# A change to a kernel

A Trainium2 kernel in Tile. Each change is traced through the code before it is run; then its result is given, and at the end why.

## The inputs

From the reference program:

~~~python
D_MODEL = 1024
BATCH = 1
SEQ = 1024
DEPTH = 1
DEC_BATCH = 8
DEC_SEQ = 1
PAST_LEN = 512
PAGE_SIZE = 128
D_MIX = D_MODEL
HEAD_DIM = 64
D_NSA = D_MIX // 2
N_HEADS = D_NSA // HEAD_DIM
N_KV = 2
GROUP = N_HEADS // N_KV
D_KV = 2 * N_KV * HEAD_DIM
CMP_BLOCK = 64
N_SELECT = 16
WINDOW = 512
Q_BLOCK = 64
D_POOL = D_MIX // 4
POOL_WINDOWS = (2, 4, 8, 16)
N_POOL_GROUPS = 4
POOL_GROUP_DIM = D_POOL // N_POOL_GROUPS
POOL_MAX = 16
D_GMLP = D_MIX - D_NSA - D_POOL
N_GMLP_GROUPS = 4
GMLP_GROUP_DIM = D_GMLP // N_GMLP_GROUPS
CHUNK = 128
D_IN = 2 * D_NSA + 3 * D_KV + 3 * N_HEADS + 2 * D_POOL + 3 * D_GMLP
EPS = 1e-6
NEG_INF = -1e30
SEL_FORCED = 1e4
SEL_INVALID = -1e4
kernel_name = 'hymba_nsa_pool_gmlp_step'
_first_inputs = setup_inputs
_narrow_inputs = setup_inputs
~~~

The reference program's inputs, by name, type and shape:

~~~text
x_prompt: float32 [1, 1024, 1024]
x_sample: float32 [8, 1, 1024]
cache_kv_cmp: float32 [1, 40, 128, 2, 2, 64]
cache_kv_sel: float32 [1, 40, 128, 2, 2, 64]
cache_kv_win: float32 [1, 8, 512, 2, 2, 64]
state_pool: float32 [1, 8, 15, 256]
page_table: int32 [8, 4]
norm_pre: float32 [1, 1024]
w_in: float32 [1, 1024, 3096]
cmp_pe: float32 [1, 2, 64, 64]
cmp_w1: float32 [1, 2, 64, 64]
cmp_w2: float32 [1, 2, 64, 64]
pool_w: float32 [1, 4, 64, 64]
pool_scale: float32 [1, 256]
gmlp_norm: float32 [1, 256]
gmlp_ws: float32 [1, 4, 128, 128]
gmlp_bs: float32 [1, 4, 128]
w_out: float32 [1, 1024, 1024]
norm_post: float32 [1, 1024]
~~~

## The kernel

This version passes the check below. Parts that the changes do not touch are left out, as marked.

~~~python
from contextlib import ExitStack
from inspect import isgeneratorfunction
import numpy as np
import concourse.bass as bass
import concourse.tile as tile
from concourse import mybir
from concourse._compat import with_exitstack
F32 = mybir.dt.float32
F16 = mybir.dt.float16
I32 = mybir.dt.int32
AF = mybir.ActivationFunctionType
ALU = mybir.AluOpType
AX = mybir.AxisListType
NT = 1032
CH = 344
NEG = -1e30
EPS = 1e-6
SLOTS = [(k, g) for g in range(4) for k in range(2)]
(G_KSK, G_KWK, G_KSV, G_KWV, G_Q, G_KCK, G_KCV, G_ZC0, G_U0, G_ZC1, G_U1,
 G_PIN0, G_ZB0, G_PIN1, G_ZB1, G_V0, G_ZA) = (0, 1, 2, 3, 4, 8, 9, 10, 11, 12, 13, 14, 15, 16, 17, 18, 19)
CP = {}
CT = {}
CE = {}
CD = {}
def _lay(table, items):
    o = 0
    for name, n in items:
        table[name] = (o, n)
        o += n
    return o
NCT = _lay(CT, [("ts", 1024), ("tw", 640)])
NCP = _lay(CP, [("tc", 128), ("mc", 128), ("sl", 8), ("bm", 8),
                ("cnt", 32), ("qsc", 4)])
# ... lines 34 to 40 stand in the diff
    nc = tc.nc
    V, S, G, Y = nc.vector, nc.scalar, nc.gpsimd, nc.sync
    PS = bass.MemoryType.PSUM
    fp = ctx.enter_context(tc.tile_pool(name="fp", bufs=2, space=PS))
    sp = ctx.enter_context(tc.tile_pool(name="sp", bufs=2, space=PS))
    op = ctx.enter_context(tc.tile_pool(name="op", bufs=2, space=PS))
    C = tc.alloc_tile_pool(name="C", bufs=1, side="left")
    W = tc.alloc_tile_pool(name="W", bufs=1, side="left")
    X = tc.alloc_tile_pool(name="X", bufs=1, side="left")
    RW = tc.alloc_tile_pool(name="RW", bufs=1, side="right")
    D = tc.alloc_tile_pool(name="D", bufs=1, side="right")
    ctx.enter_context(tc.manual_schedule())
    def mm(out, l, r, st, en):
        nc.tensor.matmul(out, lhsT=l, rhs=r, start=st, stop=en)
    bg = []
    posts = []
    hold = {}
    def bg_step():
        for g in list(bg):
            try:
                next(g)
            except StopIteration:
                bg.remove(g)
    def run_post(p):
        r = p() if p is not None else None
        if r is not None:
            bg.append(r)
            if not isgeneratorfunction(p):
                return
            try:
                next(r)
            except StopIteration:
                bg.remove(r)
    def flush():
        while posts:
            run_post(posts.pop(0))
    def need(*keys):
        n = 0
        while any(k not in hold for k in keys):
            flush()
            bg_step()
            n += 1
            assert n < 60, keys
    live = [0]
    now = [0.0]
    pool = [0.0]
    def later(us):
        pool[0] = max(pool[0], now[0]) + us
        return pool[0]
    def until(t):
        while now[0] < t:
            yield
    def busy(n=1):
        return "attn" in hold and live[0] + n > 5
    def grab(n=1):
        live[0] += n
    def wait(*keys):
        while any(k not in hold for k in keys):
            yield 0, None
    def settle():
        n = 0
        flush()
        while bg:
            bg_step()
            flush()
            n += 1
            assert n < 60
    def chunk(gen):
        r = next(gen, None)
        if r is None:
            return None
        flush()
        if r[1] is not None:
            posts.append(r[1])
        now[0] += r[0]
        return r[0]
    def drain(gen):
        while chunk(gen) is not None:
            pass
    cpt = C.tile([128, NCP], F32, name="cpt")
# ... lines 121 to 172 left out
        return W.tile(shape or [128, NT], dt, tag="t32", name=name, bufs=5)
# ... lines 174 to 191 left out
    def split_w(gi):
        raw = raws.pop(gi)
# ... lines 194 to 220 left out
    def sq_x(k):
        x = xraw.pop(k)
# ... lines 223 to 248 left out
    def nxt_load():
        if dloads:
            kind, b = dloads.pop(0)
# ... lines 252 to 318 left out
    p2 = op.tile([128, 512], F32, tag="o", name="p2")
    pq = op.tile([128, 512], F32, tag="o", name="pq")
    for k in range(4):
        t_mms(p2[:, :CH], ws2, 0, k, k == 0, False)
# ... lines 323 to 336 left out
    for k in range(4, 8):
        t_mms(p2[:, :CH], ws2, 0, k, False, k == 7)
# ... lines 339 to 380 left out
    order = [G_KSV, G_KWV, G_V0, "vg", G_Q, G_Q + 1, G_Q + 2, G_Q + 3, G_KCK, G_KCV,
             G_ZA, G_ZA + 1, G_ZA + 2, G_ZA + 3,
             G_ZC0, G_U0, G_ZC1, G_U1, G_PIN1, G_ZB1, G_PIN0, G_ZB0]
# ... lines 384 to 390 left out
    def tgroup(gi, scale, post, pre=None):
        while busy(2):
            yield 0, None
        grab()
        prefetch(gi)
        ws = wsp[gi]
        t = t32(f"t{gi}")
        for c in range(3):
            if c == 0 and pre is not None:
                evac(t, pre, c, scale)
                continue
            ps = fp.tile([128, 512], F32, tag="f", name=f"ps{gi}_{c}")[:, :CH]
            for k in range(8):
                t_mms(ps, ws, c, k, k == 0, k == 7)
            def done(c=c, ps=ps):
                evac(t, ps, c, scale)
                if c == 2:
                    return post(t)
            yield 3.5, done
# ... lines 410 to 430 left out
    def prep(kind, b):
        x = draw.pop((kind, b))
# ... lines 433 to 436 left out
    def dec_cmp():
# ... lines 438 to 441 left out
        for b in range(8):
# ... lines 443 to 446 left out
            hl = chl.pop(("c", b))
# ... lines 448 to 499 left out
    def cmp_attn(bt):
        yield from wait("kvc", "invg")
        while busy(3):
            yield 0, None
        grab(2)
        ps = fp.tile([128, 512], F32, tag="f", name=f"sc{bt}")
        for t4 in range(4):
            i = bt * 4 + t4
            for s in range(8):
                o = ps[:, t4 * 128 + s * 16:t4 * 128 + s * 16 + 16]
                mm(o, qa[:, i, s], kca[:, 0, s % 2], True, False)
                mm(o, qa[:, i, s], kca[:, 1, s % 2], False, True)
        def done():
            B4 = [128, 4, 8, 16]
            t = t32(f"ct{bt}", B4)
            tab = ccp("tc").rearrange("p (i n) -> p i n", n=16)[:, bt * 4:bt * 4 + 4]
            mk = ccp("mc").rearrange("p (i n) -> p i n", n=16)[:, bt * 4:bt * 4 + 4]
            tf = t.rearrange("p i s n -> p (i s) n")
            m = W.tile([128, 32], F32, tag="cm", name=f"cm{bt}", bufs=1)
            m3 = m.rearrange("p (i s) -> p i s", s=8)
            mb = m.unsqueeze(2).to_broadcast([128, 32, 16])
            V.tensor_tensor(t, ps.rearrange("p (i s n) -> p i s n", s=8, n=16),
                            tab.unsqueeze(2).to_broadcast(B4), ALU.add)
            yield
            V.tensor_reduce(m, tf, AX.X, ALU.max)
            V.tensor_tensor(tf, tf, mb, ALU.subtract)
            tq = t.rearrange("p i s n -> p i (s n)")
            V.tensor_tensor(t, t, ccp("sl").unsqueeze(1).unsqueeze(3).to_broadcast(B4), ALU.mult)
            S.activation(tq, tq, AF.Exp)
            yield
            V.tensor_tensor(t, t, mk.unsqueeze(2).to_broadcast(B4), ALU.mult)
            V.tensor_reduce(m, tf, AX.X, ALU.add)
            V.tensor_scalar(m, m, 1e-30, None, ALU.max)
            V.tensor_tensor(m3, m3, invg[:, bt * 4:bt * 4 + 4, :, 0], ALU.mult)
            V.reciprocal(m, m)
            V.tensor_tensor(tf, tf, mb, ALU.mult)
            hl = t32(f"chl{bt}", [128, 2, 512], F16)
            tt = t.rearrange("p i s n -> p (i s n)")
            S.activation(hl[:, 0], tt, AF.Copy)
            yield
            V.tensor_tensor(hl[:, 1], tt, hl[:, 0], ALU.subtract)
            Y.dma_start_transpose(out=pct[:, bt * 8:bt * 8 + 8], in_=hl.rearrange("p h c -> p (h c)"))
            hold[f"pct{bt}"] = 1
            grab(-2)
        yield 1.7, done
# ... lines 545 to 584 left out
    def dec_k():
        st = sp.tile([128, 2, 8, 4, 16], F32, tag="s", name="st")
        for b in range(8):
# ... lines 588 to 591 left out
            hl = chl.pop(("k", b))
# ... lines 593 to 607 left out
    def dec_soft():
# ... lines 609 to 638 left out
        s2 = sp.tile([128, 1024], F32, tag="s", name="s2")
        for br in range(2):
            o = s2[br * 64:br * 64 + 64, 512:520]
# ... lines 642 to 644 left out
        for j in range(4):
            nc.tensor.transpose(s2[:, j * 128:j * 128 + 128], sts[:, j].rearrange("p b h -> p (b h)"), cce("ident"))
        def done_b():
            pd = D.tile([128, 640], F32, tag="th", name="pd", bufs=1)
            V.tensor_tensor_reduce(pd[:, 0:520], s2[:, 0:520], cce("td"), cce("nsl"), 3e38, ALU.add, ALU.min,
# ... lines 650 to 684 left out
    def dec_v():
# ... lines 686 to 688 left out
        for b in range(8):
            if b < 7:
                prep("v", b + 1)
            hl = chl.pop(("v", b))
            if b == 0:
# ... lines 694 to 697 left out
                p2 = pcd[:, 0]
                mm(od[:, 0], vcd[:, 0], p2, False, False)
                mm(od[:, 0], vcd[0:64, 1], p2[0:64], False, False)
# ... lines 701 to 780 left out
    def vnorm():
        big = yza_t.pop("v")
# ... lines 783 to 805 left out
    def zagroup(c):
# ... lines 807 to 825 left out
        yield from half(1)
# ... lines 827 to 830 left out
            V.scalar_tensor_tensor(zt[:, 0], ps[:, 0:8], 1.0 / 64, R[:, 1024:NT], ALU.mult, ALU.mult)
            S.activation(zt[:, 1], zt[:, 0], AF.Tanh, scale=0.5)
            yield
            V.scalar_tensor_tensor(yzd[:, c], zt[:, 1], 1.0, zt[:, 0], ALU.add, ALU.mult)
            hold[f"zd{c}"] = 1
        yield 0.65, done_d
        yield from half(0)
    def dec_mix():
        need("zd0", "zd1", "zd2", "zd3")
        t = yzd
        for k in range(2):
            a = k * 64
            V.tensor_tensor(t[a:a + 64], oda[a:a + 64].rearrange("p (b k g) -> p k g b", k=2, g=4)[:, k],
                            yzd[a:a + 64], ALU.mult)
        V.tensor_scalar(t, t, 2.0 ** -11, None, ALU.mult)
        hilo(md[:, 0], md[:, 1], t)
        yield 0, None
    def post_silu(nm):
        def f(t):
            while busy():
                yield
            grab()
            y = t32(f"y{nm}")
            S.activation(y, t, AF.Tanh, scale=0.5)
            yield
            if nm[1] == "b":
                V.scalar_tensor_tensor(y, y, 1.0, t, ALU.add, ALU.mult)
            else:
                G.tensor_scalar(y, y, 1.0, None, ALU.add)
                G.tensor_tensor(y, y, t, ALU.mult)
                yield from until(later(4.0))
            grab(-1)
            yield
            hold[nm] = y
        return f
    def post_u(f2):
        def f(t):
            while f"zc{f2}" not in hold:
                yield
            G.tensor_tensor(t, t, hold.pop(f"zc{f2}"), ALU.mult)
            grab(-1)
            yield from until(later(2.3))
            hold[f"w{f2}"] = t
        return f
    def gmlp(f2):
        yield from wait("vn", f"w{f2}")
        while busy():
            yield 0, None
        grab()
        yc = t32(f"yc{f2}")
        def fin():
            V.tensor_scalar(yc[:, 1024:NT], vnd[:, f2], ccd("ws0")[:, f2:f2 + 1], ccd("bs0")[:, f2:f2 + 1],
                            ALU.mult, ALU.add)
            G.tensor_tensor(yc, yc, hold.pop(f"w{f2}"), ALU.mult)
            grab(-1)
            yield from until(later(2.3))
            yield
            S.activation(mxg[:, f2, 0], yc, AF.Copy)
            G.tensor_tensor(mxg[:, f2, 1], yc, mxg[:, f2, 0], ALU.subtract)
            grab(-1)
            yield from until(later(3.3))
            hold[f"mxg{f2}"] = 1
        for h in range(2):
            ps = fp.tile([128, 4, 128], F32, tag="f", name=f"gp{f2}{h}")
            for n4 in range(4):
                n = h * 4 + n4
                for g2 in range(2):
                    g = f2 * 2 + g2
                    o = ps[g2 * 64:g2 * 64 + 64, n4]
                    l0, l1 = vnh[:, 0, n, g * 64:g * 64 + 64], vnh[:, 1, n, g * 64:g * 64 + 64]
                    w0, w1 = wst[:, 0, g * 128:g * 128 + 128], wst[:, 1, g * 128:g * 128 + 128]
                    mm(o, l0, w0, True, False)
                    mm(o, l1, w0, False, False)
                    mm(o, l0, w1, False, True)
            def done(h=h, ps=ps):
                y4 = yc[:, h * 512:h * 512 + 512].rearrange("p (n i) -> p n i", i=128)
                V.scalar_tensor_tensor(y4, ps, 1.0 / 64, bst[:, f2].unsqueeze(1).to_broadcast([128, 4, 128]),
                                       ALU.mult, ALU.add)
                if h == 1:
                    return fin()
# ... lines 911 to 918 stand in the diff
            dsh = W.tile([128, 8, 16], F32, tag="dsh", name=f"dsh{f2}", bufs=1)
            Y.dma_start(dsh[:, :, 0:15], A["stT"][f2])
            G.dma_start(A["o_pp"][f2], t[:, 1009:1024])
            for h in range(2):
                while busy():
                    yield
                grab()
                ab = t32(f"ab{f2}{h}", [128, 2, 528])
                a, b = ab[:, 0], ab[:, 1]
                if h == 0:
                    G.memset(ab[:, :, 0:16], 0.0)
                    G.tensor_copy(a[:, 16:17], t[:, 0:1])
                    G.tensor_tensor(a[:, 17:528], t[:, 1:512], t[:, 0:511], ALU.add)
                else:
                    G.tensor_tensor(a[:, 2:528], t[:, 498:1024], t[:, 497:1023], ALU.add)
                if f2 == 0:
                    G.tensor_tensor(b[64:128, 16:528], a[64:128, 16:528], a[64:128, 14:526], ALU.add)
                else:
                    l4, l8 = (16, 16) if h == 0 else (4, 8)
                    G.tensor_tensor(b[:, l4:528], a[:, l4:528], a[:, l4 - 2:526], ALU.add)
                    G.tensor_tensor(a[:, l8:528], b[:, l8:528], b[:, l8 - 4:524], ALU.add)
                    G.tensor_tensor(b[64:128, 16:528], a[64:128, 16:528], a[64:128, 8:520], ALU.add)
                yield from until(later(4.8 if f2 else 2.4))
                df = a[:, 16:528]
                c = slice(h * 512, h * 512 + 512)
                for k in range(2):
                    r = slice(k * 64, k * 64 + 64)
                    w = (2, 4, 8, 16)[f2 * 2 + k]
                    src = (a, b)[k]
                    n0 = 0
                    if h == 0:
                        n0 = 16
                        V.tensor_tensor(df[r, 0:16], src[r, 16:32], ccp("cnt")[r, f2 * 16:f2 * 16 + 16], ALU.mult)
                        V.tensor_tensor(df[r, 0:16], df[r, 0:16], t[r, 0:16], ALU.subtract)
                    V.scalar_tensor_tensor(df[r, n0:], src[r, 16 + n0:528], 1.0 / w, t[r, h * 512 + n0:h * 512 + 512],
                                           ALU.mult, ALU.subtract)
                S.activation(hl[:, 0, c], df, AF.Copy)
                if h == 1:
                    dd = W.tile([128, 2, 8], F32, tag="sd", name=f"sd{f2}", bufs=1)
                    V.tensor_copy(dsh[:, :, 15], t[:, 1024:NT])
                    G.dma_start(A["o_ps"][f2], dsh[:, :, 1:16])
                    for k in range(2):
                        r = slice(k * 64, k * 64 + 64)
                        w = (2, 4, 8, 16)[f2 * 2 + k]
                        V.tensor_reduce(dd[r, 0], dsh[r, :, 16 - w:16], AX.X, ALU.add)
                        V.scalar_tensor_tensor(dd[r, 1], dd[r, 0], 1.0 / w, t[r, 1024:NT], ALU.mult, ALU.subtract)
                    S.activation(hl[:, 0, 1024:NT], dd[:, 1], AF.Copy)
                yield
                G.tensor_tensor(hl[:, 1, c], df, hl[:, 0, c], ALU.subtract)
                tend = later(1.2)
# ... lines 969 to 974 stand in the diff
    def poolmm(f2):
        yield from wait(f"dh{f2}", f"zb{f2}")
        mxp = hold["mx"]
        hl = mxp[:, f2]
        y = hold.pop(f"zb{f2}")
        w = wpl[:, :, f2 * 128:f2 * 128 + 128]
        def fin():
            S.activation(mxp[:, f2, 0], y, AF.Copy)
            G.tensor_tensor(mxp[:, f2, 1], y, mxp[:, f2, 0], ALU.subtract)
            grab(-1)
            yield from until(later(3.3))
            hold[f"mxp{f2}"] = 1
        for c in range(3):
            ps = fp.tile([128, 512], F32, tag="f", name=f"pp{f2}{c}")[:, :CH]
            c0 = c * CH
            mm(ps, w[:, 0], hl[:, 0, c0:c0 + CH], True, False)
            mm(ps, w[:, 0], hl[:, 1, c0:c0 + CH], False, False)
            mm(ps, w[:, 1], hl[:, 0, c0:c0 + CH], False, True)
            def done(c=c, c0=c0, ps=ps):
                V.scalar_tensor_tensor(y[:, c0:c0 + CH], ps, psc2[:, f2:f2 + 1], y[:, c0:c0 + CH],
                                       ALU.mult, ALU.mult)
                if c == 2:
                    return fin()
            yield 0.45, done
    qs = ccp("qsc")
    def weave(main, side, per):
        owed = 0.0
        while True:
            c = chunk(main)
            if c is None:
                return
            bg_step()
            owed += c
            while side and owed >= per:
                owed -= per
                if chunk(side[0]) is None:
                    side.pop(0)
                    continue
                bg_step()
    def group_q(g):
        return tgroup(G_Q + g, qs[:, g:g + 1], lambda t: post_q(g, t))
    side = [dec_cmp()]
    weave(tgroup(G_KSV, 1.0 / 64, lambda t: post_v(0, t), pre=p2[:, :CH]), side, PARAM["p0"])
    weave(tgroup(G_KWV, 1.0 / 64, lambda t: post_v(1, t)), side, PARAM["p0"])
    weave(vgroup(), side, PARAM["p0"])
    side.append(dec_gates())
    for g in range(4):
        weave(group_q(g), side, PARAM["p1"])
    flush()
    dec_q()
    side += [dec_k(), dec_soft()]
    weave(tgroup(G_KCK, 1.0 / 64, lambda t: post_kc(0, t)), side, PARAM["p2"])
    weave(tgroup(G_KCV, 1.0 / 64, lambda t: post_kc(1, t)), side, PARAM["p2"])
    side += [prompt_cmp(), dec_v()]
    Y.dma_start(ctt, A["ct"])
    for c in range(4):
        weave(zagroup(c), side, PARAM["p3"])
    while side:
        drain(side.pop(0))
    settle()
    D.release()
    AT = tc.alloc_tile_pool(name="AT", bufs=1, side="right", reuse_waits="tile")
    outp = {}
    live[0] = 0
    hold["attn"] = 1
    def spans(i):
        n = min(i + 1, 5)
        return (0, i + 1, 0), (1, n, i + 1)
    def qk(u):
        i, s0, nh = u
        nt = i + 1 + min(i + 1, 5)
        P = AT.tile([128, nh, nt * 128], F32, tag="P", name=f"P{i}_{s0}", bufs=2)
        sm = AT.tile([128, nh, 4], F32, tag="sm", name=f"sm{i}_{s0}", bufs=4)
        for h in range(nh):
            s = s0 + h
            k = s % 2
            r = slice(k * 64, k * 64 + 64)
            slope = 2.0 ** -(SLOTS[s][0] * 4 + SLOTS[s][1] + 1)
            ps = None
            banks = []
            for br, n, o in spans(i):
                T = n * 128
                if ps is None or n > 4 or i > 3:
# ... lines 1058 to 1066 left out
                banks.append((ps, z))
            for (br, n, o), (ps, z) in zip(spans(i), banks):
# ... lines 1069 to 1080 left out
        H = AT.tile([128, 2, nh, nt * 128], F16, tag="H", name=f"H{i}_{s0}", bufs=2)
# ... lines 1082 to 1098 left out
    def pv(u, pt):
        i, s0, nh = u
        nt = i + 1 + min(i + 1, 5)
        if s0 % 4 == 0:
            obank[i, s0 // 4] = op.tile([128, 512], F32, tag="o", name=f"O{i}_{s0 // 4}")
# ... lines 1104 to 1124 left out
    def combine(i, h):
        ob = obank.pop((i, h)).rearrange("p (s h d) -> p s h d", h=2, d=64)
# ... lines 1127 to 1143 left out
    def open_out():
        X.release()
        outp["O"] = tc.alloc_tile_pool(name="O", bufs=1, side="left", reuse_waits="tile")
        outp["gpb"] = outp["O"].tile([128, 1024], F32, name="gpb")
        bg.append(split_wo())
        yield 0.1, None
    def early_wo():
        load_wo(0)
        yield 0.1, None
# ... lines 1153 to 1155 left out
    def load_wo(q, pool=None):
        f = forder[q]
        if pool is None:
# ... lines 1159 to 1163 left out
        wot[f] = now[0] + 5.0
        G.dma_start(wor[f], A["wo"][f])
    def split_wo():
        todo = list(range(1, 8))
        def more():
            while todo and sum(free):
                if free[0]:
                    free[0] = 0
                    load_wo(todo.pop(0))
                elif busy():
                    return
                else:
                    free[1] -= 1
                    grab()
                    load_wo(todo.pop(0), W)
        free = [0, 2]
        more()
        for q, f in enumerate(forder):
            while f not in wor or now[0] < wot[f]:
                yield
                more()
            raw = wor.pop(f)
            w = outp["O"].tile([128, 2, 1024], F16, name=f"wo{f}")
            S.activation(w[:, 0], raw, AF.Copy, scale=64.0)
            V.scalar_tensor_tensor(w[:, 1], raw, 64.0, w[:, 0], ALU.mult, ALU.subtract)
            if f in wow:
                grab(-1)
                free[1] += 1
            else:
                free[0] = 1
            more()
            if q == 1:
                Y.dma_start(outp["gpb"], A["gpb"])
            outp[f] = w
            if q % 2:
                yield
                for x in forder[q - 1:q + 1]:
                    wo[x] = outp[x]
    def mixl(f, hl, i):
        if f < 4:
            return hold[f"ma{i}"][:, hl * 4 + f]
        t = hold["mx"] if f < 6 else mxg
        return t[:, (f - 4) % 2, hl, i * 128:i * 128 + 128]
    def outproj(i):
        O = outp["O"]
        xr = O.tile([128, 1024], F32, tag="xr", name=f"xr{i}", bufs=1)
        Y.dma_start(xr, A["xn"][i * 128:(i + 1) * 128])
        sq = O.tile([128, 4], F32, tag="sq", name=f"sq{i}", bufs=2)
        rows = {}
        while busy():
            yield 0, None
        grab()
        def fin():
            o32 = rows[0]
            G.tensor_tensor(sq[:, 2:3], sq[:, 0:1], sq[:, 1:2], ALU.add)
            G.tensor_scalar(sq[:, 2:3], sq[:, 2:3], 1.0 / 1024, 4096 * EPS, ALU.mult, ALU.add)
            G.tensor_tensor(sq[:, 3:4], sq[:, 2:3], nhalf[:, 0:1], ALU.pow)
            yield
            V.scalar_tensor_tensor(o32, o32, sq[:, 3:4], xr, ALU.mult, ALU.add)
            Y.dma_start(A["o_y"][i * 128:(i + 1) * 128], o32)
            grab(-1)
        for n in range(2):
            ps = fp.tile([128, 512], F32, tag="f", name=f"op{i}{n}")
            c = slice(n * 512, n * 512 + 512)
            for q, f in enumerate(forder):
                while f not in wo:
                    yield 0, None
                yield from wait(("mxg0", "mxg1", "mxp1", "mxp0")[q] if q < 4 else f"ma{i}")
                mm(ps, mixl(f, 0, i), wo[f][:, 0, c], q == 0, False)
                mm(ps, mixl(f, 0, i), wo[f][:, 1, c], False, False)
                mm(ps, mixl(f, 1, i), wo[f][:, 0, c], False, q == 7)
                if q < 7 and (q == 3 or len(wo) < 8):
                    yield (0.65 if len(wo) < 8 else 2.6), None
            def done(n=n, c=c, ps=ps):
                if n == 0:
                    rows[0] = t32(f"o32{i}", [128, 1024])
                o32 = rows[0]
                S.activation(o32[:, c], ps, AF.Square, accum_out=sq[:, n:n + 1])
                V.tensor_tensor(o32[:, c], ps, outp["gpb"][:, c], ALU.mult)
                if n == 1:
# ... lines 1244 to 1251 stand in the diff
        for dt in range(8):
            o = ps[:, dt * 8:dt * 8 + 8]
            for f in range(8):
                if f < 4:
                    r = md[:, 0, f], md[:, 1, f]
                else:
                    t = hold["mx"] if f < 6 else mxg
                    r = t[:, (f - 4) % 2, 0, 1024:NT], t[:, (f - 4) % 2, 1, 1024:NT]
                w = wo[f][:, :, dt * 128:dt * 128 + 128]
                mm(o, w[:, 0], r[0], f == 0, False)
                mm(o, w[:, 0], r[1], False, False)
                mm(o, w[:, 1], r[0], False, f == 7)
            if dt == 3:
                yield 2.6, None
        o32 = O.tile([128, 8, 8], F32, name="do32")
        both = W.tile([128, 2, 64], F32, tag="dsh", name="dsq", bufs=1)
        sq = both[:, 0]
        xsd = both[:, 1].rearrange("p (a b) -> p a b", a=8)
        Y.dma_start(xsd, A["xTs"])
        def done():
            S.activation(sq, ps[:, 0:64], AF.Square)
            V.tensor_copy(o32.rearrange("p a b -> p (a b)"), ps[:, 0:64])
            hold["dsq"] = 1
        yield 2.6, done
        yield from wait("dsq")
        ps2 = fp.tile([128, 512], F32, tag="f", name="dops2")
        mm(ps2[:, 0:64], one1, sq, True, True)
        def fin():
            r = O.tile([128, 8], F32, name="dor")
            V.tensor_reduce(r, ps2[:, 0:64].rearrange("p (d b) -> p b d", b=8), AX.X, ALU.add)
            V.tensor_scalar(r, r, 1.0 / 1024, 4096 * EPS, ALU.mult, ALU.add)
            G.tensor_tensor(r, r, nhalf[:, 0:8], ALU.pow)
            yield
            V.tensor_tensor(o32, o32, r.unsqueeze(1).to_broadcast([128, 8, 8]), ALU.mult)
            V.tensor_tensor(o32, o32, ccd("gpost").unsqueeze(2).to_broadcast([128, 8, 8]), ALU.mult)
            V.tensor_tensor(o32, o32, xsd, ALU.add)
            Y.dma_start(A["o_yd"], o32)
        yield 0.2, fin
    units = []
    for i in range(7, -1, -1):
# ... lines 1292 to 1325 stand in the diff
    G.dma_start(A["o_kww"], A["cwin"])
    for st in range(n + 3):
        t0 = now[0]
        flush()
        u = units[st - 1] if 1 <= st <= n else None
        if u is not None:
            P, sm = pend[u]
            H = norm_a(u, P, sm)
        if st < n:
            pend[units[st]] = qk(units[st])
        if u is not None:
# ... lines 1337 to 1348 stand in the diff
            pv(v, pend.pop(v))
            e = v[1] + v[2]
            if e % 4 == 0:
# ... lines 1352 to 1361 stand in the diff
def _consts():
    f = np.float32
    p = np.arange(128)[:, None]
    cp = np.zeros((128, NCP), f)
    ce = np.zeros((128, NCE), f)
    ct = np.zeros((128, NCT), f)
    def put(t, lay, name, v):
        o, n = lay[name]
        t[:, o:o + n] = np.asarray(v, f).reshape(-1, n) if np.ndim(v) else v
    j = np.arange(1024)[None, :]
    d = p - (j - 896)
    put(ct, CT, "ts", np.where(d >= 0, -d.astype(f), f(NEG)))
    j = np.arange(640)[None, :]
    d = p - j + 512
    put(ct, CT, "tw", np.where((d >= 0) & (d < 512), -d.astype(f), f(NEG)))
    i = np.arange(8)[None, :, None]
    n = np.arange(16)[None, None, :]
    d = 128 * i + p[:, :, None] - (64 * (n + 1) - 1)
    put(cp, CP, "tc", np.where(d >= 0, -d.astype(f), f(NEG)).reshape(128, 128))
    put(cp, CP, "mc", (d >= 0).reshape(128, 128))
    heads = np.array([k * 4 + g for k, g in SLOTS])
    sl = 2.0 ** -(heads + 1.0)
    put(cp, CP, "sl", np.broadcast_to(sl[None], (128, 8)))
    put(cp, CP, "bm", (p // 16) == np.arange(8)[None])
    t = np.arange(16)[None]
    cnt = np.zeros((128, 2, 16))
    for f2 in range(2):
        w = np.where(p < 64, (2, 8)[f2], (4, 16)[f2])
        cnt[:, f2] = 1.0 / np.minimum(w, t + 1)
    put(cp, CP, "cnt", cnt.reshape(128, 32))
    g = np.arange(4)[None]
    put(cp, CP, "qsc", 2.0 ** ((p // 64) * 4 + g + 1) / 512.0)
    put(ce, CE, "ident", np.eye(128))
    put(ce, CE, "bones", (p // 64) == (np.arange(128)[None] // 64))
    put(ce, CE, "tril", p <= np.arange(128)[None])
    b = (p // 8) % 8
    h = p % 8
    put(ce, CE, "oneh", b == np.arange(8)[None])
    s = np.arange(512)[None]
    d = 512 - s + 0 * p
    ok = (p < 64) | (d < 512)
    td = np.concatenate([np.where(ok, -d.astype(f), f(NEG)),
                         np.where(b == np.arange(8)[None], f(0), f(NEG))], axis=1)
    put(ce, CE, "td", td)
    c = np.arange(64)[None]
    put(ce, CE, "tcd", np.where(b == c // 8, -(512.0 - (64 * (c % 8 + 1) - 1)), NEG))
    gs = np.zeros((128, 8, 3))
    for x in range(128):
        gs[x, SLOTS.index((h[x, 0] // 4, h[x, 0] % 4))] = 1.0
    put(ce, CE, "gsel", gs.reshape(128, 24))
    put(ce, CE, "nsl", -(2.0 ** -(h + 1.0)))
    return cp, ce, ct
_SPEC = {
    "o_y": (1024, 1024), "o_yd": (128, 8, 8), "o_kc": (2, 128, NT), "o_ks": (2, 128, NT), "o_kw": (2, 128, NT),
    "o_kww": (8, 511, 256), "o_pp": (2, 128, 15), "o_ps": (2, 128, 8, 15), "o_gv": (128, 256),
    "o_gvs": (128, 2, 8),
}
def _layout(inp):
    a = {k: np.asarray(v) for k, v in inp.items()}
    c = np.ascontiguousarray
    x = a["x_prompt"][0]
    xs = a["x_sample"][:, 0]
    r = {}
    xT = np.concatenate([x.T, xs.T], axis=1)
    r["xT"] = c(xT.reshape(8, 128, NT))
    r["xTs"] = c(xs.T.reshape(8, 128, 8).transpose(1, 0, 2))
    r["xn"] = c(x)
    r["xs"] = c(xs)
    w = a["w_in"][0]
    cols = np.cumsum([0, 512, 256, 256, 256, 24, 512, 256, 256, 256, 256, 256])
    q, kc, ks, kw, gl, za, pin, zb, u, v, zc = [w[:, cols[i]:cols[i + 1]] for i in range(11)]
    perm = lambda m: m.reshape(-1, 2, 4, 64).transpose(0, 2, 1, 3).reshape(-1, 512)
    q, za = perm(q), perm(za)
    gl = gl.reshape(-1, 2, 4, 3).transpose(0, 2, 1, 3).reshape(-1, 24)
    wt = [ks[:, :128], kw[:, :128], ks[:, 128:], kw[:, 128:]]
    wt += [q[:, i * 128:i * 128 + 128] for i in range(4)]
    wt += [kc[:, :128], kc[:, 128:], zc[:, :128], u[:, :128], zc[:, 128:], u[:, 128:],
           pin[:, :128], zb[:, :128], pin[:, 128:], zb[:, 128:], v[:, :128]]
    wt += [za[:, i * 128:i * 128 + 128] for i in range(4)]
    kt = lambda m: m.reshape(8, 128, -1).transpose(1, 0, 2)
# ... lines 1442 to 1483 left out
def kernel(**inputs):
    import concourse.bacc as bacc
    from concourse.bass_utils import run_bass_kernel_spmd
# ... lines 1487 to 1509 left out
~~~

## The check

Each version is built for the chip and then run in the instruction-level simulator with its race detector on. The run must end, and the outputs must be finite and agree with the reference within bounds. A version can fail by a data race, a semaphore race, a deadlock, NaN or inf, wrong values, a read of memory that it has not written, or a refusal by the build. The simulator fills memory that was never written with NaN and refuses most reads of bytes that still belong to an earlier tile. Tile gives a tile its slot at its first write; tiles of one tag take their slots in the order in which the code first writes them, while other ready work may be reordered; a deadlock over slots is found when the kernel is built.

## Change 1, to the kernel above

~~~diff
--- before.py
+++ after.py
@@ -34,7 +34,7 @@
 NCE = _lay(CE, [("ident", 128), ("bones", 128), ("tril", 128), ("oneh", 8), ("td", 520), ("tcd", 64),
                 ("gsel", 24), ("nsl", 1)])
 NCD = _lay(CD, [("gpre", 8), ("gpost", 8), ("psc", 2), ("gn", 2), ("ws0", 2), ("bs0", 2)])
-PARAM = {"step": 4.8, "p0": 4.0, "p1": 4.0, "p2": 1.8, "p3": 2.5}
+PARAM = {"s1": 5.2, "s2": 5.4, "banks": 2, "p0": 4.0, "p1": 4.0, "p2": 1.8, "p3": 2.5}
 NCX = 128 + 256 + 256
 @with_exitstack
 def tile_hymba(ctx: ExitStack, tc: tile.TileContext, A: dict):
@@ -911,8 +911,9 @@
             yield 1.4, done
     def post_pin(f2):
         def f(t):
-            while "mxg0" not in hold or "mxg1" not in hold:
+            while "mxg0" not in hold or "mxg1" not in hold or hold.get("pin"):
                 yield
+            hold["pin"] = 1
             if "mx" not in hold:
                 hold["mx"] = C.tile([128, 2, 2, NT], F16, tag="mxp", name="mxp")
             hl = hold["mx"][:, f2]
@@ -969,6 +970,7 @@
                 grab(-1)
             V.tensor_tensor(hl[:, 1, 1024:NT], dd[:, 1], hl[:, 0, 1024:NT], ALU.subtract)
             grab(-1)
+            hold["pin"] = 0
             yield from until(tend)
             hold[f"dh{f2}"] = 1
         return f
@@ -1244,8 +1246,8 @@
                     return fin()
             yield 2.6, done
     def dec_out():
+        yield from wait("mxp0", "mxp1", "mxg0", "mxg1")
         O = outp["O"]
-        yield from wait("mxp0", "mxp1", "mxg0", "mxg1")
         while len(wo) < 8:
             yield 0, None
         ps = fp.tile([128, 512], F32, tag="f", name="dops")
@@ -1292,34 +1294,36 @@
         nh = (4, 2, 2, 1, 1, 1, 1, 1)[i]
         units += [(i, s, nh) for s in range(0, 8, nh)]
     fill = []
+    side = []
     def take(budget):
-        while budget > 0 and fill:
+        banks = 0
+        c = 0
+        while side and c == 0:
+            c = chunk(side[0])
+            if c is None:
+                side.pop(0)
+                c = 0
+            elif c == 0:
+                break
+        if c:
+            budget -= c
+            banks = 1
+        while budget > 0 and fill and banks < PARAM["banks"]:
             c = chunk(fill[0])
             if c is None:
                 fill.pop(0)
                 continue
             if c == 0:
                 break
+            banks += len(posts) > 0
             budget -= c
         return min(budget, 0.0)
-    def mixed(a, b, *keys):
-        yield from wait(*keys)
-        for x in a:
-            yield x
-            y = next(b, None)
-            if y is not None and y[0]:
-                yield y
-        yield from b
-    fill += [cmp_attn(1), dec_mix(),
-             mixed(tgroup(G_ZC0, 1.0 / 64, post_silu("zc0")), cmp_attn(0)),
-             tgroup(G_U0, 1.0 / 128, post_u(0)),
-             mixed(tgroup(G_ZC1, 1.0 / 64, post_silu("zc1")), gmlp(0)),
-             mixed(tgroup(G_U1, 1.0 / 128, post_u(1)), iter(()), "mxg0"),
-             mixed(tgroup(G_PIN1, 1.0 / 64, post_pin(1)), gmlp(1)),
-             mixed(tgroup(G_ZB1, 1.0 / 64, post_silu("zb1")), iter(()), "mxg1"),
-             mixed(tgroup(G_PIN0, 1.0 / 64, post_pin(0)), poolmm(1)), early_wo(),
-             mixed(tgroup(G_ZB0, 1.0 / 64, post_silu("zb0")), iter(()), "mxp1"),
-             open_out(), poolmm(0)]
+    fill += [tgroup(G_ZC0, 1.0 / 64, post_silu("zc0")), tgroup(G_U0, 1.0 / 128, post_u(0)),
+             tgroup(G_ZC1, 1.0 / 64, post_silu("zc1")), tgroup(G_U1, 1.0 / 128, post_u(1)),
+             tgroup(G_PIN1, 1.0 / 64, post_pin(1)), tgroup(G_ZB1, 1.0 / 64, post_silu("zb1")),
+             tgroup(G_PIN0, 1.0 / 64, post_pin(0)), early_wo(), tgroup(G_ZB0, 1.0 / 64, post_silu("zb0")),
+             open_out()]
+    side += [cmp_attn(1), dec_mix(), cmp_attn(0), gmlp(0), gmlp(1), poolmm(1), poolmm(0), dec_out()]
     pend = {}
     n = len(units)
     owed = 0.0
@@ -1337,12 +1341,12 @@
             pend[u] = norm_b(u, P, sm, H)
         bg_step()
         if st >= n:
-            take(PARAM["step"])
+            take(PARAM["s2" if "O" in outp else "s1"])
         else:
             i, s0, nh = units[st]
             size = nh * (i + 1 + min(i + 1, 5))
             now[0] += 0.19 * size
-            owed = take(owed + PARAM["step"] - 0.19 * size)
+            owed = take(owed + PARAM["s2" if "O" in outp else "s1"] - 0.19 * size)
             now[0] = max(now[0], t0 + 0.33 * size + 0.8)
         if st >= 3:
             v = units[st - 3]
@@ -1352,10 +1356,10 @@
                 run_post(lambda: combine(v[0], v[1] // 4))
             if e == 8:
                 fill.append(outproj(v[0]))
-    fill.insert(1, dec_out())
-    while fill:
+    while fill or side:
         take(1.0)
         bg_step()
+        now[0] += 1.0
     settle()
     for p in (AT, RW, outp["O"], W, C):
         p.release()
~~~

### Trace

**1. The hunks, in order.**
- `PARAM`: `step` becomes `s1`, `s2` and `banks`.
- `post_pin`: a build-time flag `hold["pin"]` is taken before the `mx`, `dsh`, `sd` and `ab` tiles and cleared after the last use of `dd`.
- `dec_out`: the `wait` moves above `O = outp["O"]`.
- `take`: a second list `side` gives one chunk first, and `banks` caps the posted chunks. It touches tag "f" (`fp`, 2 slots) and tag "t32" (5 slots).
- `fill`/`side`: `mixed` is gone. The `tgroup`s stay in `fill`; `cmp_attn`, `dec_mix`, `gmlp`, `poolmm` and `dec_out` go to `side`.
- Step loop: `s2` once `outp["O"]` exists, else `s1`.
- Tail: loops over `fill or side` and adds 1.0 to `now`.

**2. First trips.** Does `side` get through `cmp_attn(0)` before `live` rises? Size at i=7 is 1*(8+5)=13, so each step adds 5.2-2.47=2.73.
- st=0: `cmp_attn(1)` gives 1.7 (live 2), then ZC0 chunk 0 (live 3). The flush inside that chunk runs the first segment of `done`. Owed is 2.73-5.2=-2.47.
- st=1: `bg_step` runs segment 2. `cmp_attn(1)` ends, `dec_mix` yields 0 and the side loop breaks. Budget 0.26 admits ZC0 chunk 1.
- st=2: segment 3. `cmp_attn(0)` sees 3+3>5 and yields 0. Budget is -0.51.
- st=3: segment 4 sets `pct1` and does `grab(-2)`, so live is 1. `cmp_attn(0)` is admitted, 1+3=4.

`pct1` is set before `pv` in st=3. `cm` (bufs=1) has had all its uses emitted before `cm0`. This closes on `while busy(3)` together with `grab(-2)`.

**3. Can `live` jam at `gmlp`?** The old key gates on U1, ZB1 and ZB0 are gone, so `fill` may run ahead. The worst set is w0, w1, PIN1, ZB1, which is live 4. PIN0 needs `busy(2)` false, so it stops. `gmlp(0)` needs one: 4+1=5 is not above 5, so it goes in. Its `fin` gives back w0, then `yc`, leaving 3. PIN0 enters (4), `gmlp(1)` enters (5) and leaves 3: PIN1, ZB1, PIN0. A `post_silu` that finds 5 waits only for a holder that finishes without it. No jam here.

**4. Can `live` jam at `post_pin`?** ZB0 may enter at 3, making 4 with PIN1, ZB1, PIN0. `outproj(7)` takes one for its whole life and needs `mxp0`. If it took the fifth before `post_pin(1)` got `ab`, the loop would never end.

`outproj(7)` follows three ZB0 chunks of 3.5 and `open_out`. ZB0 enters only after `gmlp(1)` did its last `grab(-1)`; from there `mxg1` needs only `later(3.3)`. ZB0 costs 10.5 against about 3 per step, so several steps pass and `post_pin(1)` holds `ab` first.

Between h=0 and h=1, `grab(-1)` is followed by the next `while busy()` with no yield, so nobody takes the place. At the end `post_pin(1)` frees `ab` and `t` and clears `pin`. `post_pin(0)`, later in `bg`, resumes in the same pass with live at most 3. The jam is not reached.

**5. The `pin` flag.** `dsh` and `sd` have bufs=1. Would two `post_pin` bodies interleave on them? `hold.get("pin")` is None at first, then 1, and becomes 0 only after `V.tensor_tensor(hl[:, 1, 1024:NT], dd[:, 1], ...)`, the last use of `dd` and later than every use of `dsh`. `dec_out` takes tag "dsh" after `mxp0` and `mxp1`. Closed.

**6. The two `fp` slots.** `outproj` keeps a partial bank across yields, and `dec_out` keeps `dops` across the yield at dt==3. `chunk` calls `next(gen)` before `flush()`, so a new first write may precede the posted evacuation of the latest chunk.
- Bank O partial with `poolmm` c posted: the next chunk is `outproj`, which writes O only, or yields 0; either flushes. In the step loop `flush()` also heads each step.
- `dops` partial: that chunk set `banks = 1`; an `outproj` chunk with a post makes 2 and the loop stops. The next `take` begins with the second half of `dops`, which allocates no `fp` tile and flushes before n=1 starts.
- Tail, without a leading flush: after a `poolmm` chunk the budget is 0.55, so `outproj` runs or yields 0 and flushes. `dops2` comes after `dsq`, set once `dops` has been read.
- Ordinary pairs, such as `gmlp` with `tgroup`, use two banks; the flush inside `tgroup`'s chunk evacuates the first and the next step's flush the second.

The Trainium skill's PSUM page lets two groups run side by side when they do not share a bank × quadrant; here each bank is its own tile, so one `start` does not clear another's bits.

**7. `open_out` against the moved readers.** `X.release()` now may come before `poolmm(1)`, where earlier it came after. `poolmm(1)` reads `wpl`, `psc2`, `mxp` and `zb1`, the same sources that `poolmm(0)` read after the release in the passing version. All `gmlp` matmuls and the `vnd` read are issued before ZB0 can enter (step 4), hence before the release. `dec_mix` and both `cmp_attn` finish far earlier. The homes of `vnh` and `wst` are in lines left out, but this order does not depend on them.

**8. `dec_out` early.** `outp["O"]` must exist. `mxp0` needs `zb0`, several `bg_step`s, three `poolmm(0)` chunks and `later(3.3)`, while `open_out` is the next `fill` entry after ZB0 and waits for nothing. `while len(wo) < 8` covers the weights, and `md` comes from `dec_mix`, earlier on `side`.

Could the sync queue lock? `xr` (bufs=1) of the next `outproj` waits for the last `fin` on V. `take` serves `side` first, so the load of `xsd` stands on sync ahead of the next `outproj`'s `xr`, and the two do not cross.

**9. Data order of `mxp`.** `fin` of `poolmm` overwrites `mxp[:, f2, 0]`, whose old contents are the `hl` operand. It runs after the c==2 matmuls, and `outproj` waits for `mxp1` and `mxp0` by key. Tile orders accesses to one tile. Closed.

**10. End of the build.** `until` needs `now` to move: the tail adds 1.0 each trip. `split_wo` takes `wor` in `forder` order and loads in the same order, so it ends. `settle()` allows 60 trips without moving `now`, but every `until` belongs to a key that `outproj` or `dec_out` has already waited for. What remains in `bg` are the plain `fin`s. No name `step` or `mixed` remains in the printed lines.

**11. Space and weights.** No new tile or larger shape appears. The `tgroup` order still matches `order`, and `early_wo` still stands between PIN0 and ZB0, so prefetch keeps its sequence. The slot count of the `ma` tiles is in lines left out; `outproj(7)` starts no later by the budgets, since about 17 of side work no longer stands ahead of it in `fill`.

**12. Weighing.** The riskiest change is letting `fill` run to `outproj(7)` while the pool path still needs a t32 place. It closes because `post_pin` retakes `ab` without a yield and ZB0's three chunks outlast the `mxg1` delay. The second is the partial bank under two lists, closed by the `banks` limit and the flush inside `chunk`. No fault was met, so the forecast is a pass, with a build hang as the residual risk.

Verdict before the run: it passes the check (chance of passing: 80 in 100).

### Result

The version passed the check.

## Why change 1 passed

A near version deadlocked:

~~~text
DeadlockException: Deadlock detected!
Tile dsh0_5699 (needed by I-5700, InstDMACopy from kernel.py::920) is waiting for a slot of tag 'dsh' of pool 'W' (bufs=1); all of that tag's slots are held by dsh1_5600.
Tile H4_1_5846 (needed by I-5847, InstActivation from kernel.py::1085) is waiting for a slot of tag 'H' of pool 'AT' (bufs=2); all of that tag's slots are held by H4_0_5795, H5_7_5734.
If the tiles on a line above must be live at the same time, raise bufs= for their tag or give some of them another tag.
  line 1496, in kernel: with tile.TileContext(nc) as tc:
~~~

From that version to this one:

~~~diff
--- before.py
+++ after.py
@@ -35,5 +35,5 @@
                 ("gsel", 24), ("nsl", 1)])
 NCD = _lay(CD, [("gpre", 8), ("gpost", 8), ("psc", 2), ("gn", 2), ("ws0", 2), ("bs0", 2)])
-PARAM = {"s1": 6.0, "s2": 5.4, "banks": 2, "p0": 4.0, "p1": 4.0, "p2": 1.8, "p3": 2.5}
+PARAM = {"s1": 5.2, "s2": 5.4, "banks": 2, "p0": 4.0, "p1": 4.0, "p2": 1.8, "p3": 2.5}
 NCX = 128 + 256 + 256
 @with_exitstack
@@ -912,6 +912,7 @@
     def post_pin(f2):
         def f(t):
-            while "mxg0" not in hold or "mxg1" not in hold:
+            while "mxg0" not in hold or "mxg1" not in hold or hold.get("pin"):
                 yield
+            hold["pin"] = 1
             if "mx" not in hold:
                 hold["mx"] = C.tile([128, 2, 2, NT], F16, tag="mxp", name="mxp")
@@ -970,4 +971,5 @@
             V.tensor_tensor(hl[:, 1, 1024:NT], dd[:, 1], hl[:, 0, 1024:NT], ALU.subtract)
             grab(-1)
+            hold["pin"] = 0
             yield from until(tend)
             hold[f"dh{f2}"] = 1
~~~

The weakest place is tag `dsh` of pool `W`, declared with `bufs=1` and written first by `Y.dma_start(dsh[:, :, 0:15], A["stT"][f2])`. Both `post_pin` bodies wait for `mxg0` and `mxg1`. The new `fill` list lets PIN0 run without `mixed`'s `"mxg1"` gate on ZB1 ahead of it, so both bodies can be waiting when `mxg1` arrives.

In the near version, `post_pin(1)` then traces the load of `dsh1` and yields at `until(...)`. `post_pin(0)` can trace the load of `dsh0` before the `h == 1` uses of `dsh1` are traced. The message shows exactly that: `dsh0_5699`, needed by I-5700, waits for the only slot, held by `dsh1_5600`. The second line, `H4_1_5846` waiting for `H4_0_5795` and `H5_7_5734`, likely closes the cycle: transposes of H queue on sync behind I-5700, and the ops that would free `dsh1` stand behind I-5847. The readers of H are left out.

Here `or hold.get("pin")` holds the second body back, and `hold["pin"] = 0` comes after the last use of both `dsh` and `dd`. In the older passing kernel, ZB1's gate and its three 3.5 chunks put PIN0 well after `post_pin(1)` began. `s1` also went from 6.0 to 5.2; no run separates its effect.

On a chip. No chip run of this version is shown, and a pass in the simulator leaves that open.

The trace in hindsight. The forecast was right. Step 5 decided it: the flag keeps the two bodies off the single `dsh` and `sd` slots. Step 12 left that out of its risk ranking.

Step 11 is false in "about 17 of side work no longer stands ahead of it in `fill`". Two `cmp_attn` (3.4), two `gmlp` (5.6) and two `poolmm` (2.7) make 11.7. The figure 17.1 adds 5.4 for `dec_out`, which the old code inserted by `fill.insert(1, dec_out())` only after the unit loop.

The numbers of steps 2 and 3 recount correctly. Step 7 rests partly on left-out allocations, and step 11 leaves the `ma` slots open. The pass settles the t32 and bank doubts of steps 4 and 6 for this schedule.

To carry over. When generators that share a `bufs=1` tag lose the gate that kept them apart, check that the second one's first write is traced only after the first one's last use, or that none of the ops that would free the slot depend on that write or stand behind it. A build-time flag spanning first write to last use, as here, secures that order.
